# A change to a kernel

A Trainium2 kernel in raw Bass. Each change is traced through the code before it is run; then its result is given, and at the end why.

## The inputs

From the reference program:

~~~python
D_MODEL = 1024
BATCH = 1
SEQ = 256
DEPTH = 1
GRID_W = 64
CTX_LEN = 256
EPS = 1e-6
ROPE_THETA = 10000.0
Q_BLOCK = 128
DIFF_HEADS = 4
DIFF_HEAD_DIM = 64
DIFF_V_DIM = 2 * DIFF_HEAD_DIM
DIFF_WIDTH = DIFF_HEADS * DIFF_V_DIM
DIFF_SCALE = DIFF_HEAD_DIM ** -0.5
MLA_HEADS = 4
MLA_NOPE = 128
MLA_ROPE = 64
MLA_V = 128
MLA_Q_RANK = 256
MLA_KV_RANK = 128
MLA_WIDTH = MLA_HEADS * MLA_V
MLA_SCALE = (MLA_NOPE + MLA_ROPE) ** -0.5
MIX_WIDTH = DIFF_WIDTH + MLA_WIDTH
ROPE_PAIRS = DIFF_HEAD_DIM // 4
IN_SPLITS = (DIFF_HEADS * 2 * DIFF_HEAD_DIM,
             DIFF_HEADS * 2 * DIFF_HEAD_DIM,
             DIFF_HEADS * DIFF_V_DIM,
             MLA_Q_RANK,
             MLA_KV_RANK,
             MLA_ROPE)
IN_COLS = sum(IN_SPLITS)
N_EXPERTS = 32
TOP_K = 4
D_FF = 1024
SWIGLU_LIMIT = 7.0
SWIGLU_ALPHA = 1.702
MOE_BLOCK = 128
PLE_DIM = 256
MIX_WIDTH_2 = D_MODEL
POOL_WIDTH = MIX_WIDTH_2 // 2
POOL_WINDOWS = (2, 4, 8, 16)
N_POOL_GROUPS = len(POOL_WINDOWS)
def setup_inputs(seed=0):
    out = dict(first_inputs(seed))
    for name, value in second_inputs(seed + 1).items():
        if name != "x":
            out[name + "_2"] = value
    return out
def setup_inputs(seed=0):
    import zlib
    import numpy as np
    out = dict(_drawn_inputs(seed))
    spreads = {}
    factors = {'attn_norm_w': 3.856,
     'q_norm_w': 8.0,
     'kv_norm_w': 8.0,
     'lambda_q1': 4.064,
     'lambda_q2': 64.0,
     'lambda_k2': 3.886,
     'subln_w': 12.773,
     'router_b': 26.702,
     'b1': 28.535,
     'b2': 35.641,
     'attn_sinks_2': 5.295,
     'ln1_b_2': 2.892,
     'ln2_b_2': 3.158,
     'b_ple_gate_2': 8.0,
     'ffn_norm_w': 4.26}
    for name, (base, spread) in spreads.items():
        noise = np.random.default_rng([zlib.crc32(name.encode()), seed]).standard_normal(out[name].shape)
        drawn = base * np.exp(spread * noise) if base else spread * noise
        out[name] = __import__('jax').numpy.asarray(drawn.astype(out[name].dtype))
    for name, factor in factors.items():
        out[name] = (out[name] * factor).astype(out[name].dtype)
    return out
~~~

## The kernel

This version passes the check below. Parts that the changes do not touch are left out, as marked.

~~~python
from contextlib import ExitStack
import concourse.bass as bass
from concourse import mybir
F32 = mybir.dt.float32
F32R = mybir.dt.float32r
I32 = mybir.dt.int32
U32 = mybir.dt.uint32
ALU = mybir.AluOpType
ACT = mybir.ActivationFunctionType
AX = mybir.AxisListType.X
P = 128
D = 1024
KD = D // P
T = 256
NT = T // P
EPS = 1e-6
H = 4
DQ, DK, DV, CQ, CKV, KR = 0, 512, 1024, 1536, 1792, 1920
IN_COLS = 1984
Q_RANK, KV_RANK, NOPE, ROPE = 256, 128, 128, 64
# ... lines 21 to 23 left out
KEYS = 2 * T
# ... lines 25 to 28 left out
ROUNDS = T // CAP
# ... lines 30 to 37 left out
SLOTS = 12
SLOT = 2048
ADA0 = [("ada0", k) for k in range(KD)]
W_IN = [("w_in", k) for k in range(KD)]
# ... lines 42 to 50 left out
assert PAIR_CHUNKS == 2 * SLOTS
# ... lines 52 to 54 left out
CHUNK = {c: n for n, c in enumerate(FRONT)}
CHUNK.update({c: N_FRONT + N_MOE + n for n, c in enumerate(BACK)})
ROUNDED = 4
BACK_SLOTS = SLOTS - ROUNDED
# ... lines 59 to 68 left out
SPLIT_BY_POOL = list(range(AHEAD)) + [SPLIT.index(("w_out2", 0)), SPLIT.index(("w_out2", 2))]
# ... lines 70 to 73 left out
FREED_BY_PAIR = [(n % SLOTS, n) for n in range(N_BEFORE - SLOTS, N_BEFORE) if n % SLOTS < BACK_SLOTS]
SLOT_OF, USE_OF, AFTER = {}, {}, {}
for _c, _n in CHUNK.items():
    if _n < N_BEFORE:
        SLOT_OF[_c], USE_OF[_c], AFTER[_c] = _n % SLOTS, _n // SLOTS + 1, _n - SLOTS + 1
    else:
        _m = _n - N_BEFORE
        _s, _last = FREED_BY_PAIR[_m % BACK_SLOTS]
# ... lines 82 to 87 stand in the diff
        AFTER[_c] = N_PROJ
FRONT_TILES = (
# ... lines 90 to 96 stand in the diff
PRODUCTS_IN_STEP = {4: [0], 5: [1], 6: [2], 7: [3], 8: [4], 9: [5, 6], 10: [7]}
def second_order(n_units):
    order = []
    for i in range(n_units + 3):
        steps = [("score", i), ("turn", i - 2), ("value", i - 3)]
        if i == 1:
            steps.insert(1, ("pool", 0))
# ... lines 104 to 138 left out
GATES = [(0, 0, 512), (0, 512, 1024), (1, 0, 512), (1, 512, 768), (1, 768, 1024)]
def place_tiles():
    held, at = [0] * 8, {}
    def put(name, bank):
        at[name] = (bank, held[bank])
        held[bank] += 1
    for part in (FRONT_TILES, BACK_TILES):
        for n, name in enumerate(part):
# ... lines 147 to 149 left out
    for n, name in enumerate(SECOND_TILES):
# ... lines 151 to 153 left out
    for n, name in enumerate([f"wide{t}_{c}" for t in range(NT) for c in range(2)]):
# ... lines 155 to 164 left out
def build(nc, a, out):
    with ExitStack() as ctx:
# ... lines 167 to 174 left out
        def over(name, shape, place, skip=0):
            return nc.alloc_sbuf_tensor_at(name, shape, F32, offset=address[place] + 4 * skip)
        sems, count = {}, {}
        def sem(name):
            if name not in sems:
                sems[name] = ctx.enter_context(nc.semaphore(name))
                count[name] = 0
            return sems[name]
        banks = [ctx.enter_context(nc.psum_tensor(f"bank{i}", [P, 512], F32)) for i in range(8)]
        ring = sb("ring", [P, SLOTS, SLOT])
        ident = sb("ident", [P, P])
        ones = sb("ones", [P, P])
        xc = sb("xc", [P, 4, D])
        xn = sb("xn", [P, 4, D])
        hT = sb("hT", [P, KD, KEYS])
# ... lines 190 to 192 left out
        vecT = sb("vecT", [P, 16])
        mrows = sb("mrows", [P, 3, 512])
        modT = sb("modT", [P, 2, 16])
        scol = sb("scol", [P, 2, KD])
        lamv = sb("lamv", [P, 4, 64])
        lam = sb("lam", [P, 8])
        rope_cos = sb("rope_cos", [P, NT, 64])
        rope_sin = sb("rope_sin", [P, NT, 32])
# ... lines 201 to 206 left out
        cq = sb("cq", [P, NT, Q_RANK])
        ckv = sb("ckv", [P, 4, KV_RANK])
        kr = sb("kr", [P, 4, 2, ROPE])
        dkT = xc[:, 0:2, :].rearrange("p a (h k) -> p (a h) k", h=2)
        dqT = sb("dqT", [P, H, T])
        cqT = cq[:]
        ckvT = ckv[:].rearrange("p t c -> p (t c)")
        krT = kr[:].rearrange("p t a c -> p (t a c)")
# ... lines 215 to 241 left out
        iota_s = mrows[:, 0, P:P + CAP]
        below = mrows[:, 0, 0:P]
# ... lines 244 to 249 left out
        b1raw = hT[0:2 * E, 0:4, :].rearrange("p k c -> p (k c)")
        b2raw = dqT[0:2 * E, :, :].rearrange("p h t -> p (h t)")
        ahead_i = ropet[0:2 * E, 1, 320:320 + P].bitcast(I32)
        evens_i = ropet[0:2 * E, 1, 448:448 + PAIRS].bitcast(I32)
        ahead = lamv[0:2 * E, 0:2, :].rearrange("p a c -> p (a c)")
        evens = lamv[0:2 * E, 2, 0:PAIRS]
        out2 = o[:, 0, :]
        gs = mrows[:, 1:3, :].rearrange("p a n -> p (a n)")
# ... lines 258 to 262 left out
        ln2g, ln2b = xc[:, 0, :], xc[:, 1, :]
        bands = hT[:, 4:8, :].rearrange("p g (k t) -> p g k t", k=NT)
        w_pool = cq[:].rearrange("p t (g c) -> p (t g) c", g=2)
# ... lines 266 to 269 left out
        x2 = xc[:, 2:4, :]
# ... lines 271 to 275 left out
        k2T = sq[:, 0:KVH * T].rearrange("p (h t) -> p h t", h=KVH)
# ... lines 277 to 286 left out
        pick = over("pick", [2 * E, P], "csig")
        b1rows = over("b1rows", [2 * E, 2 * FF], "dv")
        b2rows = over("b2rows", [2 * E, D], "xc")
        w_hi = over("w_hi", [P, ROUNDED, SLOT], "ring", BACK_SLOTS * SLOT)
        qkv_hi = over("qkv_hi", [P, KD, QKV[1] - QKV[0]], "ring", BACK_SLOTS * SLOT)
        slopes = over("slopes", [P, QH, P], "dqT")
        ones_r = over("ones_r", [P, P], "mrows", P + CAP)
        sink_hi = over("sink_hi", [P, QH], "mrows", 2 * P + CAP)
        sink_parts = over("sink_parts", [P, 2, QH], "mrows", 2 * P + CAP + QH)
        sink_rows = over("sink_rows", [P, QH, 2], "mrows", 2 * P + CAP + 3 * QH)
        masks = [over("mask0", [P, P + 2], "rope_cos"), over("mask1", [P, 2 * P], "cT")]
        w_lo = over("w_lo", [P, BACK_SLOTS, SLOT], "ring")
# ... lines 299 to 305 stand in the diff
        x_lo = over("x_lo", [P, KD, T], "hT")
        h_lo = over("h_lo", [P, KD, T], "hT", 4 * KEYS)
        wide_hi = over("wide_hi", [P, HELD, 512], "hT")
        wide_lo_a = over("wide_lo_a", [P, 512], "hT", HELD * 512)
        wide_lo_b = over("wide_lo_b", [P, 2, 512], "dk", 2 * 512)
        wide_lo = [wide_lo_a[:], wide_lo_b[:, 0, :], wide_lo_b[:, 1, :]]
        gate_hi_a = over("gate_hi_a", [P, 2, SLOT], "bc")
        gate_hi_b = over("gate_hi_b", [P, SLOT], "sq")
        gate_hi_c = over("gate_hi_c", [P, SLOT], "cq")
        gate_z = hT[:, 0:4, :]
        tile_at = place_tiles()
        def full(name):
            return sem(f"bank_full{tile_at[name][0]}")
        def drained(name):
            return sem(f"bank_drained{tile_at[name][0]}")
        def use(name):
            return tile_at[name][1]
        def bank(name):
            return banks[tile_at[name][0]]
        def claim(pe, name):
            if use(name):
                pe.wait_ge(drained(name), use(name))
            return bank(name)
        def take(eng, name):
            eng.wait_ge(full(name), use(name) + 1)
            return bank(name)
        def wait_read(eng, name):
            eng.wait_ge(drained(name), use(name) + 1)
        def stepper(eng, link):
            def step(ins, name=None, tile=None, wait=True):
                if tile is not None:
                    s, v = drained(tile), use(tile) + 1
                else:
                    s = sem(name or link)
                    count[name or link] += 1
                    v = count[name or link]
                ins.then_inc(s, 1)
                if wait:
                    eng.wait_ge(s, v)
            return step
        def ring_wait(eng, chunk):
            eng.wait_ge(sem(f"landed{SLOT_OF[chunk]}"), 16 * USE_OF[chunk])
        def slot(chunk):
            return ring[:, SLOT_OF[chunk], :]
        def used_wait(eng, chunk):
            kind, k = chunk
            if kind == "w_ple":
                eng.wait_ge(full("ple1_1"), use("ple1_1") + 1)
            elif kind == "ff1":
                eng.wait_ge(full(f"part{k}"), use(f"part{k}") + 1)
            elif kind == "ff2" and k < 15:
                eng.wait_ge(sem("wide_used"), k + 1)
            elif chunk == ("ff2", 15):
                eng.wait_ge(full("wide1_1"), use("wide1_1") + 1)
            elif chunk == ("w_out2", 3):
                eng.wait_ge(full("wo21_1"), use("wo21_1") + 1)
            elif chunk == ("w_in2", 7):
# ... lines 363 to 371 stand in the diff
            gate_homes = [gate_hi_a[:, 0, :], gate_hi_a[:, 1, :], gate_hi_b[:], gate_hi_c[:]]
            kind, j = SPLIT[n]
            if kind == "w_in2":
                return qkv_hi[:, j, :]
            if kind == "w_in2u":
                return w_lo[:, SLOT_OF["w_in2", j], IN2:IN2 + POOLED[1]]
            return gate_homes[j] if kind == "gate" else w_hi[:, IN_RING_HI.index(SPLIT[n]) % ROUNDED, :]
        def of_ring(n):
            kind, j = SPLIT[n]
            cols = {"w_in2": QKV, "w_in2u": POOLED}.get(kind, (0, SLOT))
            return ("w_in2", j) if kind == "w_in2u" else (kind, j), slice(*cols)
        def round_weights(act, n):
# ... lines 384 to 387 left out
            act.activation(hi_of(n).bitcast(F32R), slot(chunk)[:, cols], ACT.Copy).then_inc(sem("w_rounded"), 1)
        def rest_of_weights(eng, n):
            chunk, cols = of_ring(n)
            eng.wait_ge(sem("w_rounded"), n + 1)
            eng.tensor_tensor(w_lo[:, SLOT_OF[chunk], cols].bitcast(F32R), slot(chunk)[:, cols], hi_of(n), ALU.subtract)\
                .then_inc(sem("w_split_pool" if n in SPLIT_BY_POOL else "w_split"), 1)
        def split_weights(pe, part):
# ... lines 395 to 400 left out
            return (hi_of(n).bitcast(F32R), w_lo[:, SLOT_OF[chunk], cols].bitcast(F32R))
        def source(kind, k):
            if kind[:3] == "ada":
                t = int(kind[3])
                return a["w_ada"][0, k * P:(k + 1) * P, t * SLOT:(t + 1) * SLOT], slice(0, SLOT), None
            if kind == "w_in":
                return a["w_in"][0, k * P:(k + 1) * P, :], slice(0, IN_COLS), None
# ... lines 408 to 413 left out
            if kind == "ff1":
                return a["w_ff1_2"][0, :, k * 256:(k + 1) * 256].rearrange("(k p) n -> p k n", p=P), slice(0, SLOT), KD
            pairs = {"w_out2": "w_out_2", "ff2": "w_ff2_2", "w_ple": "w_ple_2", "gate": "w_ple_gate_2"}
            if kind in pairs:
                return (a[pairs[kind]][0, k * 2 * P:(k + 1) * 2 * P, :].rearrange("(k p) n -> p k n", p=P),
                        slice(0, SLOT), 2)
            if kind == "w_out":
                return a["w_out"][0, k * 2 * P:(k + 1) * 2 * P, :].rearrange("(k p) n -> p k n", p=P), slice(0, SLOT), 2
        def load_chunk(sp, chunk):
            src, cols, parts = source(*chunk)
            dst = slot(chunk)[:, cols]
# ... lines 425 to 431 left out
            sp.dma_start(dst, src).then_inc(sem(f"landed{SLOT_OF[chunk]}"), 16)
# ... lines 433 to 464 left out
        def sp_overflow(sp):
            count_ = load_most(sp)
            with sp.If(count_ > CAP):
                sp.wait_ge(sem("ring_freed"), N_FRONT + N_MOE)
                for r in range(1, ROUNDS):
                    with sp.If(count_ > r * CAP):
                        with sp.Fori(0, PAIRS) as pair:
                            pair_loads(sp, pair + (r - 1) * PAIRS, pair, OVER)
                        sp.wait_ge(moe("ring_freed", OVER), SLOTS + r * N_MOE)
        def block_landed(pe, n, i, which):
            pe.wait_ge(moe(f"block_landed{block_slot(i) // 2}", which), (n * 2 + (2 * i // SLOTS + 1)) * 16)
# ... lines 476 to 487 left out
        def hidden(pe, n, which):
            pe.wait_ge(moe("xt_read", which), n + 1)
            for k in range(KD):
                at = k // 2 * 2
# ... lines 492 to 562 left out
        def act_rest(act, n, which):
# ... lines 564 to 569 left out
            act.activation(selgT, banks[SHARE_BANK][:, 0:T], ACT.Copy).then_inc(moe("share_read", which), 1)
# ... lines 571 to 618 left out
        def _(sp):
            sp.dma_start(xc[:, 0:2, :], a["ctx"][0].rearrange("(t p) d -> p t d", p=P)).then_inc(sem("ctx_in"), 16)
            sp.dma_start(xc[:, 2:4, :], a["x"][0].rearrange("(t p) d -> p t d", p=P)).then_inc(sem("x_in"), 16)
# ... lines 622 to 628 left out
            for n, (t, lo, hi) in enumerate(GATES):
                sp.wait_ge(sem("out_done"), n + 1)
                sp.dma_start(out[0, t * P:(t + 1) * P, lo:hi], x2[:, t, lo:hi]).then_inc(sem("stored"), 16)
            sp.wait_ge(sem("stored"), 16 * len(GATES))
        @block.gpsimd
        def _(pool):
            step = stepper(pool, "pool_link")
            step(pool.memset(ident[:], 0.0))
            step(pool.affine_select(out=ident[:], in_=ident[:], compare_op=ALU.not_equal, fill=1.0, base=0,
                                    pattern=[[-1, P]], channel_multiplier=1), "consts")
            step(pool.memset(ones[:], 1.0), "consts")
# ... lines 640 to 650 stand in the diff
            step(pool.memset(below, 1.0))
            step(pool.affine_select(out=below, in_=below, compare_op=ALU.is_gt, fill=0.0, base=0,
                                    pattern=[[1, P]], channel_multiplier=-1), "below_done")
            step(pool.iota(iota_i, pattern=[[1, CAP]], base=0, channel_multiplier=0), "iota_done")
            for at in (0, E):
                step(pool.iota(ahead_i[at:at + E, :], pattern=[[-1, 2], [0, CAP]], base=0, channel_multiplier=1), "iota_done")
            step(pool.iota(evens_i, pattern=[[2, PAIRS]], base=0, channel_multiplier=0), "iota_done")
            wait_read(pool, "wo1_1")
            for at in (0, E):
                pool.dma_start(b1raw[at:at + E, :], a["b1"][0]).then_inc(sem("bias_in"), 16)
                pool.dma_start(b2raw[at:at + E, :], a["b2"][0]).then_inc(sem("bias_in"), 16)
            pool.wait_ge(sem("hf_done"), 2 * NT)
            for dst, name in ((final_w, "final_norm_w"), (ln1g, "ln1_g_2"), (ln1b, "ln1_b_2")):
                src = a[name] if name != "final_norm_w" else a[name].rearrange("(a n) -> a n", a=1)
                pool.dma_start(dst, src.broadcast_to([P, D])).then_inc(sem("norm_in"), 16)
# ... lines 666 to 668 left out
            pool.dma_start(sinks, a["attn_sinks_2"].broadcast_to([P, QH])).then_inc(sem("mix_in"), 16)
# ... lines 670 to 672 left out
            for h in range(QH):
                step(pool.tensor_scalar(slopes[:, h, :].bitcast(F32R), ident[:], SLOPES[h], None, ALU.mult), "consts")
            pool.wait_ge(sem("mix_in"), 80)
            for blk in range(NT):
# ... lines 677 to 679 left out
                step(pool.tensor_scalar(ends.bitcast(F32R), ident[:, 0:1] if blk else ident[:, 0:2], 0.0, None, ALU.mult),
# ... lines 681 to 685 left out
            step(pool.tensor_tensor(sink_parts[:, 1, :], sinks, sink_hi[:], ALU.subtract), "consts")
            for i, part in enumerate((sink_hi[:], sink_parts[:, 1, :])):
                step(pool.tensor_tensor(sink_parts[:, i, :], part, ident[:, i:i + 1].broadcast_to([P, QH]), ALU.mult), "consts")
# ... lines 689 to 693 left out
            pool.dma_start(ln2g, a["ln2_g_2"].broadcast_to([P, D])).then_inc(sem("norm2_in"), 16)
            pool.dma_start(ln2b, a["ln2_b_2"].broadcast_to([P, D])).then_inc(sem("norm2_in"), 16)
            pool.dma_start(b_gate, a["b_ple_gate_2"].broadcast_to([P, D])).then_inc(sem("b_gate_in"), 16)
# ... lines 697 to 699 left out
        def _(act):
            step = stepper(act, "act_link")
            def load(dst, src, name, inc=16):
                act.dma_start(dst, src).then_inc(sem(name), 16)
            load(small[0:8, :], a["c"][0].rearrange("(r n) -> r n", n=P), "c_in")
            load(small[8:16, :], a["c_ctx"].rearrange("(r n) -> r n", n=P), "c_in")
            load(small[32:40, :], a["attn_norm_w"][0].rearrange("(r n) -> r n", n=P), "vec_in")
            load(small[40:42, :], a["q_norm_w"][0].rearrange("(r n) -> r n", n=P), "vec_in")
            load(small[42:43, :], a["kv_norm_w"][0].rearrange("(r n) -> r n", n=P), "vec_in")
            load(small[43:44, :], a["subln_w"][0].rearrange("(r n) -> r n", n=P), "vec_in")
            load(small[44:48, :], a["pool_scale_2"][0].rearrange("(r n) -> r n", n=P), "vec_in")
            act.wait_ge(sem("c_in"), 16 * 2)
            step(act.activation(csig[:], small[0:16, :], ACT.Sigmoid), "csig_done")
            act.wait_ge(sem("ctx_in"), 16)
            for t in range(4):
                if t == 2:
                    act.wait_ge(sem("x_in"), 16)
# ... lines 717 to 726 stand in the diff
            for k in range(SPLIT_FROM, KD):
# ... lines 728 to 738 stand in the diff
            for t in range(4):
                if t == 2:
                    act.wait_ge(sem("ms_done"), 2)
                    step(act.activation(stat[:, 24:30], stat[:, 18:24], ACT.Sqrt), "root_done")
                if t < 2:
                    step(act.activation(dk[:, t, :], take(act, f"proj{t}_1")[:], ACT.Copy), tile=f"proj{t}_1")
                step(act.activation(dv[:, t, :], take(act, f"proj{t}_2")[:], ACT.Copy), tile=f"proj{t}_2")
            for h in range(H):
                b = take(act, f"dkT{h}")
                step(act.activation(dkT[:, h, :], b[:], ACT.Copy), tile=f"dkT{h}")
            for j in range(2):
                b = take(act, f"dqT{j}")
                step(act.activation(dqT[:, 2 * j:2 * j + 2, :], b[:].rearrange("p (h t) -> p h t", h=2),
                                    ACT.Copy, scale=DIFF_SCALE), tile=f"dqT{j}")
            for j in range(2):
                b = take(act, f"qnope{j}")
                if j == 0:
                    act.wait_ge(full("proj3_2"), use("proj3_2") + 1)
                    load(bc[:, 2, :], a["ffn_norm_w"].broadcast_to([P, D]), "ffnw_in")
                step(act.activation(qnT[:, 2 * j:2 * j + 2, :], b[:].rearrange("p (h t) -> p h t", h=2),
                                    ACT.Copy, scale=MLA_SCALE), tile=f"qnope{j}")
            act.wait_ge(full("proj3_2"), use("proj3_2") + 1)
            for h in range(H):
                b = take(act, f"knope{h}")
                step(act.activation(knT[:, h, :], b[:], ACT.Copy), tile=f"knope{h}")
            for what, u in skewed_order(len(UNITS)):
                kind, h, t = UNITS[u]
                if what == "score":
                    for c in range(2 if kind == "d" else 1):
                        b = take(act, f"s{u}_{c}")
                        act.wait_ge(sem("neg_max"), max_no(u, c))
                        if u >= 2 and c == 0:
                            act.wait_ge(full(f"pT{u - 2}"), use(f"pT{u - 2}") + 1)
                        step(act.activation(prob[:, u % 2, c, :], b[:], ACT.Exp, bias=psum_sum[:, u, c:c + 1],
                                            accum_out=psum_sum[:, u, 2 + c:3 + c]), tile=f"s{u}_{c}")
                elif what == "turn":
                    b = take(act, f"pT{u}")
                    if u >= 2:
                        act.wait_ge(full(f"av{u - 2}"), use(f"av{u - 2}") + 1)
                    step(act.activation(probT[:, u % 2, :], b[:], ACT.Copy), tile=f"pT{u}")
# ... lines 779 to 781 left out
            for j in (2, 3):
                b = take(act, f"mixT{j}")
                step(act.activation(mixT[:, 2 * j:2 * j + 2, :], b[:].rearrange("p (k t) -> p k t", k=2), ACT.Copy),
                     tile=f"mixT{j}")
            act.wait_ge(sem("x1_done"), 2)
            step(act.activation(xn[:, 0, :], xc[:, 2, :], ACT.Square, accum_out=stat[:, 0:1]), "ss2_done")
            act.wait_ge(sem("ms_done"), 4)
            step(act.activation(stat[:, 4:5], stat[:, 2:3], ACT.Sqrt), "root_done")
            def feed_forward_turned(t):
                for j in range(4):
                    b = take(act, f"hfT{t}_{j}")
                    step(act.activation(hfT[:, 2 * j:2 * j + 2, t * P:(t + 1) * P],
                                        b[:, 0:2 * P].rearrange("p (k t) -> p k t", k=2), ACT.Copy), tile=f"hfT{t}_{j}")
# ... lines 795 to 808 left out
            for rows, raw in ((b1rows, b1raw), (b2rows, b2raw)):
                step(act.activation(rows[:].bitcast(F32R), raw, ACT.Copy), "bias_rounded", wait=False)
# ... lines 811 to 839 left out
            def rounded(name, dst, k=2):
                b = take(act, name)
                step(act.activation(dst.bitcast(F32R), b[:].rearrange("p (k t) -> p k t", k=k), ACT.Copy), "tile_rounded",
                     wait=False)
# ... lines 844 to 860 left out
            for what, u in second_order(len(UNITS2)):
                h, blk = UNITS2[u]
                w = 2 * P if blk else P + 1
                if what == "score":
                    if u >= 4:
                        act.wait_ge(full(f"tw{u - 4}"), use(f"tw{u - 4}") + 1)
# ... lines 867 to 894 left out
            for j in range(16):
# ... lines 896 to 902 left out
                step(act.activation(wide_hi[:, j % HELD, :].bitcast(F32R), wide[:, j % 2, :], ACT.Copy), "wide_rounded",
                     wait=False)
# ... lines 905 to 915 left out
            for i in range(2):
                b = take(act, f"gate1_{1 + i}")
                step(act.activation(gate_z[:, 3, i * 256:(i + 1) * 256], b[:, 0:256], ACT.Sigmoid), "gate_done", wait=False)
        @block.vector
        def _(dve):
# ... lines 921 to 931 left out
            for t in range(4):
                step(V.tensor_scalar(xn[:, t, :], xc[:, t, :], stat[:, 12 + t:13 + t], None, ALU.mult), "xn_done",
                     wait=t == 3)
            step(V.tensor_copy(vecT[:], take(dve, "vecT")[:, 0:16]), tile="vecT")
            b = take(dve, "ada0")
            dve.wait_ge(sem("bada0_in"), 32)
            step(V.tensor_tensor(mrows[:, 0, :], b[:], mrows[:, 0, :], ALU.add), tile="ada0")
            b = take(dve, "modT")[:].rearrange("p (b q r) -> p r q b", b=4, q=4)
            for i in range(2):
                step(V.tensor_copy(modT[:, i, :].rearrange("p (q b) -> p q b", q=4), b[:, i]),
                     tile="modT" if i else None)
            for i in range(2):
                step(V.scalar_tensor_tensor(out=scol[:, i, :], in0=modT[:, i, 8:16], scalar=1.0, in1=vecT[:, 0:8],
                                            op0=ALU.add, op1=ALU.mult))
            def modulate(k):
                wait_read(dve, f"hT{k}")
                for i in (1, 0):
                    at = hT[:, k, 0:T] if i else hT[:, k, T:KEYS]
                    step(V.tensor_scalar(at, at, scol[:, i, k:k + 1], modT[:, i, k:k + 1], ALU.mult, ALU.add),
                         "hT_done", wait=False)
            for k in range(SPLIT_FROM + 1):
                modulate(k)
            for k in range(SPLIT_FROM, KD):
                if k + 1 < KD:
                    modulate(k + 1)
# ... lines 957 to 966 stand in the diff
            for n in range(2):
                step(V.tensor_tensor_reduce(lamv[:, 2 * n, :], lamv[:, 2 * n, :], lamv[:, 2 * n + 1, :], 1.0, 0.0,
                                            ALU.mult, ALU.add, lam[:, n:n + 1]), "lam_sums" if n else None)
            dve.wait_ge(sem("lam_exp"), 1)
            step(V.tensor_tensor(lam[:, 4:5], lam[:, 3:4], lam[:, 2:3], ALU.subtract))
            step(V.tensor_scalar(lam[:, 5:6], lam[:, 4:5], -LAM_INIT, None, ALU.add))
            def rotate(dst, src, t, n, last):
                w = n * 64
                cos = rope_cos[:, t, :].unsqueeze(1).broadcast_to([P, n, 64])
# ... lines 976 to 979 left out
                for half in range(2):
                    for axis in range(2):
                        sin = rope_sin[:, t, axis * 16:axis * 16 + 16].unsqueeze(1).broadcast_to([P, n, 16])
                        step(V.tensor_tensor(r[:, axis::2, half, :], s[:, axis::2, 1 - half, :], sin, ALU.mult),
                             wait=half == 1 and axis == 1)
                o0 = ropet[:, 0, 0:w].rearrange("p (n f c) -> p n f c", f=2, c=16)
                d = dst.rearrange("p (n f c) -> p n f c", f=2, c=16)
                step(V.tensor_tensor(d[:, :, 0, :], o0[:, :, 0, :], r[:, :, 0, :], ALU.subtract))
                step(V.tensor_tensor(d[:, :, 1, :], o0[:, :, 1, :], r[:, :, 1, :], ALU.add), **last)
            dve.wait_ge(sem("rope_in"), 32)
            for t in range(4):
                name = f"proj{t}_3"
                b = take(dve, name)
                at = 0 if t < 2 else Q_RANK
                if t >= 2:
                    step(V.tensor_copy(cq[:, t - 2, :], b[:, 0:Q_RANK]))
                step(V.tensor_copy(ckv[:, t, :], b[:, at:at + KV_RANK]))
                krs = b[:, at + KV_RANK:at + KV_RANK + ROPE]
# ... lines 998 to 1005 left out
            for t in range(2):
                step(V.tensor_tensor_reduce(sq[:, 0:Q_RANK], cq[:, t, :], cq[:, t, :], 1.0, 0.0, ALU.mult, ALU.add,
# ... lines 1008 to 1011 left out
            step(V.reciprocal(stat[:, 30:36], stat[:, 24:30]))
            for t in range(4):
                step(V.tensor_scalar(ckv[:, t, :], ckv[:, t, :], stat[:, 30 + t:31 + t], None, ALU.mult), "lat_done")
            for t in range(2):
                step(V.tensor_scalar(cq[:, t, :], cq[:, t, :], stat[:, 34 + t:35 + t], None, ALU.mult), "lat_done")
            for t in (2, 3):
# ... lines 1018 to 1031 stand in the diff
            for t in range(4):
                b = take(dve, f"mv{t}")
                step(V.tensor_copy(mv[:, t, :], b[:]), tile=f"mv{t}")
            b = take(dve, "qrT")
            step(V.tensor_scalar(qrT, b[:].rearrange("p (j t) -> p j t", j=2), MLA_SCALE, None, ALU.mult), tile="qrT")
            for what, u in skewed_order(len(UNITS)):
                kind, h, t = UNITS[u]
# ... lines 1039 to 1042 left out
                elif what == "value":
                    b = take(dve, f"av{u}")
                    at = h * P + (0 if kind == "d" else 512)
                    step(V.tensor_scalar(o[:, t, at:at + P], b[:, 0:P], psum_sum[:, u, 4:5], None, ALU.mult),
                         tile=f"av{u}")
                if what == "mix":
                    last = f"s{u}_1" if kind == "d" else f"s{u}_0"
                    wait_read(dve, f"s{u}_0")
                    wait_read(dve, last)
# ... lines 1052 to 1061 left out
                if what == "value" and u == 9:
                    for t_ in range(NT):
                        for h_ in range(H):
                            n = t_ * H + h_
# ... lines 1066 to 1069 left out
                if what == "value" and u == 12:
                    dve.wait_ge(sem("root_done"), 3)
                    step(V.reciprocal(stat[:, 56:64], stat[:, 48:56]))
                    for t_ in range(NT):
                        heads = o[:, t_, 0:512].rearrange("p (h c) -> p h c", h=H)
                        by = stat[:, 56 + t_ * H:56 + t_ * H + H].unsqueeze(2).broadcast_to([P, H, P])
                        step(V.tensor_tensor(heads, heads, by, ALU.mult), "sub_done")
                    step(V.tensor_scalar(vecT[:, 11:12], vecT[:, 11:12], 1.0 - LAM_INIT, None, ALU.mult))
                if what == "value" and u == 3:
                    dve.wait_ge(sem("bada_in"), 64)
                    for i in (1, 2):
                        b = take(dve, f"ada{i}")
                        step(V.tensor_tensor(mrows[:, i, :], b[:], mrows[:, i, :], ALU.add), tile=f"ada{i}")
# ... lines 1083 to 1148 left out
            for n, (rows, raw) in enumerate(((b1rows, b1raw), (b2rows, b2raw))):
                dve.wait_ge(sem("bias_rounded"), n + 1)
                step(V.tensor_tensor(rows[E:2 * E, :].bitcast(F32R), raw[E:2 * E, :], rows[E:2 * E, :], ALU.subtract),
                     "bias_split", wait=False)
# ... lines 1153 to 1168 left out
            for t in range(NT):
# ... lines 1170 to 1173 left out
                for half in range(2):
                    cols = slice(half * 512, half * 512 + 512)
                    step(V.scalar_tensor_tensor(out=x2[:, t, cols], in0=x2[:, t, cols], scalar=stat[:, 6 + t:7 + t],
                                                in1=final_w[:, cols], op0=ALU.mult, op1=ALU.mult), "x2_done", wait=False)
# ... lines 1178 to 1198 left out
            for what, u in second_order(len(UNITS2)):
# ... lines 1200 to 1207 left out
                elif what == "turn":
                    b = take(dve, f"tw{u}")
                    if u >= 2:
                        dve.wait_ge(full(f"vw{u - 2}"), use(f"vw{u - 2}") + 1)
# ... lines 1212 to 1278 left out
            for n in range(6):
                if n < 3:
                    t, c = divmod(n, 2)
                    b = take(dve, f"gate{t}_{c}")
                    step(V.tensor_tensor(gate_z[:, n, :], b[:], b_gate[:, c * 512:(c + 1) * 512], ALU.add), "gate_in",
                         wait=False)
                if n >= 1:
                    t, lo, hi = GATES[n - 1]
                    z = gate_z[:, min(n - 1, 3), lo % 512:lo % 512 + hi - lo]
                    dve.wait_ge(sem("gate_done"), n)
                    step(V.tensor_tensor(z, z, ple[:, t, lo:hi], ALU.mult))
                    step(V.tensor_tensor(x2[:, t, lo:hi], x2[:, t, lo:hi], z, ALU.add), "out_done")
        @block.tensor
        def _(pe):
            def mm(out_, lhsT, rhs, first, last):
                return pe.matmul(out_, lhsT, rhs, start=first, stop=last, skip_group_check=True)
            def mm3(out_, lhsT, rhs, first, last):
                (ah, al), (bh, bl) = lhsT, rhs
                mm(out_, ah, bh, first, False)
                mm(out_, ah, bl, False, False)
                return mm(out_, al, bh, False, last)
# ... lines 1300 to 1303 left out
            pe.transpose(b[:, 0:16], small[0:16, :], ident[0:16, 0:16]).then_inc(full("cT"), 1)
            def ada(t, ks=range(KD)):
                name = f"ada{t}"
                b = claim(pe, name) if ks[0] == 0 else bank(name)
                for k in ks:
                    n = (name, k)
                    ring_wait(pe, n)
                    for q in range(4):
                        m = mm(b[32 * q:32 * q + 32, :], cT[:, k, :], slot(n)[:, q * 512:(q + 1) * 512],
# ... lines 1313 to 1315 left out
                if ks[-1] == KD - 1:
                    m.then_inc(full(name), 1)
                    pe.wait_ge(full(name), use(name) + 1)
# ... lines 1319 to 1321 left out
            for k in range(KD):
                b = claim(pe, f"hT{k}")
                for t in range(4):
                    m = pe.transpose(b[:, t * P:(t + 1) * P], xn[:, t, k * P:(k + 1) * P], ident[:])
                m.then_inc(full(f"hT{k}"), 1)
            ada(0, range(0, 4))
            pe.wait_ge(sem("vec_in"), 16 * 5)
            b = claim(pe, "vecT")
            pe.transpose(b[:, 0:16], small[32:48, :], ident[32:48, 32:48]).then_inc(full("vecT"), 1)
            ada(0, range(4, KD))
            wait_read(pe, "ada0")
            b = claim(pe, "modT")
# ... lines 1334 to 1348 stand in the diff
                    ring_wait(pe, ("w_in", k))
                    pe.wait_ge(sem("hT_done"), 2 * k + 2)
# ... lines 1351 to 1363 stand in the diff
            wait_read(pe, "proj0_1")
            wait_read(pe, "proj1_1")
            wait_read(pe, "proj2_1")
            wait_read(pe, "proj3_1")
            for h in range(H):
                b = claim(pe, f"dkT{h}")
                for t in range(4):
                    m = pe.transpose(b[:, t * P:(t + 1) * P], dk[:, t, h * P:(h + 1) * P], ident[:])
                m.then_inc(full(f"dkT{h}"), 1)
            wait_read(pe, "proj2_0")
            wait_read(pe, "proj3_0")
            for j in range(2):
                b = claim(pe, f"dqT{j}")
                for hh in range(2):
                    for t in range(NT):
                        h = 2 * j + hh
# ... lines 1380 to 1385 stand in the diff
            m.then_inc(full("ckvT"), 1)
            pe.wait_ge(sem("kr_done"), 4)
            b = claim(pe, "krT")
# ... lines 1389 to 1399 stand in the diff
            wait_read(pe, "cqT")
            b = claim(pe, "qrope")
            for t in range(NT):
                for k in range(2):
                    m = mm(b[:, t * 256:(t + 1) * 256], cqT[:, k, t * P:(t + 1) * P], wq[:, k, :, NOPE:NOPE + ROPE],
                           k == 0, k == 1)
            m.then_inc(full("qrope"), 1)
            for j in range(2):
                b = claim(pe, f"qnope{j}")
                for hh in range(2):
                    for k in range(2):
                        m = mm(b[:, hh * T:(hh + 1) * T], wq[:, k, 2 * j + hh, 0:NOPE], cqT[:, k, :], k == 0, k == 1)
                m.then_inc(full(f"qnope{j}"), 1)
            pe.wait_ge(full("qnope1"), use("qnope1") + 1)
# ... lines 1414 to 1416 left out
            wkv = slot(nk)[:, 0:1024].rearrange("p (h c) -> p h c", h=H)
            wait_read(pe, "ckvT")
            for h in range(H):
                b = claim(pe, f"knope{h}")
                mm(b[:], wkv[:, h, 0:NOPE], ckvT, True, True).then_inc(full(f"knope{h}"), 1)
            for t in range(4):
                b = claim(pe, f"mv{t}")
                m = mm(b[:], ckvT[:, t * P:(t + 1) * P], wkv[:, :, NOPE:2 * NOPE], True, True)
                m.then_inc(full(f"mv{t}"), 1)
            pe.wait_ge(full("mv3"), use("mv3") + 1)
# ... lines 1427 to 1429 left out
            for j in range(2):
                for t in range(NT):
                    m = pe.transpose(b[:, j * T + t * P:j * T + (t + 1) * P], qr[:, t, j * P:(j + 1) * P], ident[:])
            m.then_inc(full("qrT"), 1)
            for what, u in skewed_order(len(UNITS)):
                kind, h, t = UNITS[u]
                if what == "score" and kind == "d":
                    if u == 0:
                        for x in ("dkT3", "dqT1", "proj3_2", "proj2_2", "proj1_2", "proj0_2"):
                            wait_read(pe, x)
                    for c in range(2):
                        b = claim(pe, f"s{u}_{c}")
                        rows = slice(64 * c, 64 * c + 64)
                        mm(b[:], dqT[rows, h, t * P:(t + 1) * P], dkT[rows, h, :], True, True)\
                            .then_inc(full(f"s{u}_{c}"), 1)
                elif what == "score":
                    if UNITS[u - 1][0] == "d":
                        for x in ("knope3", "qnope1", "krT", "qrT", "mv3"):
# ... lines 1448 to 1450 left out
                    mm(b[:], qnT[:, h, t * P:(t + 1) * P], knT[:, h, :], True, False)
                    mm(b[:], qrT[rows, h // 2, t * P:(t + 1) * P], krT[rows, :], False, True)\
# ... lines 1453 to 1508 left out
            for t in range(NT):
# ... lines 1510 to 1516 left out
                if t == 0:
                    pe.wait_ge(full("wo1_1"), use("wo1_1") + 1)
# ... lines 1519 to 1525 left out
                mm(b[:, 0:E], ones[0:1, :], rb[:], False, True).then_inc(full(f"logits{t}"), 1)
# ... lines 1527 to 1539 left out
            mm(b[:, 2 * E:3 * E], ones[:], chosen[:, 1, :], False, True).then_inc(full("rank"), 1)
# ... lines 1541 to 1549 left out
            pe.sem_inc(moe("ring_freed", OVER), SLOTS)
# ... lines 1551 to 1632 left out
            for what, u in second_order(len(UNITS2)):
                h, blk = UNITS2[u]
                w = 2 * P if blk else P + 1
                if what == "score":
# ... lines 1637 to 1642 left out
                    for i in range(2):
                        rows = slice(HD * i, HD * i + HD)
                        mm(b[i][:, 1:w], q2T[rows, h, blk * P:(blk + 1) * P], k2T[rows, h // 2, blk:blk + w - 1], False, True)                            .then_inc(full(f"sw{u}_{i}"), 1)
                elif what == "turn":
# ... lines 1647 to 1649 left out
                    for i in range(2):
                        for n in range(blk + 1):
                            at = i * T + (n * P if blk else 1)
# ... lines 1653 to 1655 left out
                elif what == "value":
# ... lines 1657 to 1660 left out
                    for i in range(2):
                        for n in range(blk + 1):
                            at = (i * (blk + 1) + n) * P
# ... lines 1664 to 1740 left out
            def wide_sum(j, tokens):
# ... lines 1742 to 1744 left out
                for t in tokens:
                    for c in range(2):
                        for kk in range(2):
                            at = kk * T + t * P
# ... lines 1749 to 1790 left out
def shape_tables():
# ... lines 1792 to 1802 left out
    for g, w in enumerate((2, 4, 8, 16)):
        for t in range(T):
            lo = max(t + 1 - w, 0)
# ... lines 1806 to 1827 left out
~~~

## The check

Each version is built for the chip and then run in the instruction-level simulator with its race detector on. The run must end, and the outputs must be finite and agree with the reference within bounds. A version can fail by a data race, a semaphore race, a deadlock, NaN or inf, wrong values, a read of memory that it has not written, or a refusal by the build. The simulator fills memory that was never written with NaN and refuses most reads of bytes that still belong to an earlier tile. The race detector takes semaphore waits and drains, with what follows from them, as order. Queue order serves between TensorE's matmuls and transposes, except in the row-tile case below; on another engine it does not order a compute instruction's write after an earlier compute instruction's read, whatever the distance. It also counts as data races, when nothing orders them, two engines on one PSUM bank and 32-partition quadrant, reads included; two matmuls from different row tiles of one tiling mode into one bank and quadrant; and two Pool instructions in which different Q7 cores both read or both write the same 16 partitions, the cores being counted from each operand's start partition. A wait on an engine's compute instruction covers its earlier compute instructions. Most reads of SBUF or PSUM bytes last written under another tensor's name are refused, padding included.

## Change 1, to the kernel above

~~~diff
--- before.py
+++ after.py
@@ -82,6 +82,7 @@
         SLOT_OF[_c], USE_OF[_c] = _s, len(range(_s, N_FRONT, SLOTS)) + _m // BACK_SLOTS + 1
         AFTER[_c] = _last + 1
 SPLIT_FROM = 2
+HALVES = [(0, SLOT // 2), (SLOT // 2, IN_COLS)]
 N_PROJ = CHUNK[("w_in", KD - 1)] + 1
 for _c, _n in CHUNK.items():
     if N_PROJ <= _n < N_PROJ + SLOTS - KD:
@@ -90,7 +91,7 @@
     ["cT"] + [f"hT{k}" for k in range(KD)] + ["vecT", "ada0", "modT"]
     + [f"proj{t}_{c}" for t in range(2) for c in (1, 2, 3)]
     + ["proj2_3", "proj3_3"] + [f"proj{t}_{c}" for t in (2, 3) for c in (0, 1, 2)]
-    + [f"dkT{h}" for h in range(H)] + ["dqT0", "dqT1"] + ["ckvT", "krT", "cqT"]
+    + [f"dkT{h}" for h in range(H)] + ["dqT0", "dqT1"] + ["cqT", "ckvT", "krT"]
     + ["qrope", "qnope0", "qnope1"] + [f"knope{h}" for h in range(H)] + [f"mv{t}" for t in range(4)] + ["qrT"]
 )
 UNITS = [("d", h, t) for h in range(H) for t in range(NT)] + [("m", h, t) for h in range(H) for t in range(NT)]
@@ -299,7 +300,10 @@
         first_spare = N_PROJ % SLOTS
         in_hi_a = over("in_hi_a", [P, SLOTS - KD, SLOT], "ring", first_spare * SLOT)
         in_hi_b = over("in_hi_b", [P, 2, SLOT], "bc")
-        in_lo = {k: over(f"in_lo{k}", [P, SLOT], "ring", SLOT_OF["w_in", k] * SLOT) for k in range(SPLIT_FROM, KD)}
+        in_hi_c = over("in_hi_c", [P, SLOT], "xc")
+        in_hi_d = over("in_hi_d", [P, SLOT // 2], "dqT")
+        in_hi_e = over("in_hi_e", [P, SLOT // 2], "mrows", 512)
+        in_lo = {k: over(f"in_lo{k}", [P, SLOT], "ring", SLOT_OF["w_in", k] * SLOT) for k in range(KD)}
         tok_hi = over("tok_hi", [P, KD, KEYS], "xn")
         tok_lo = over("tok_lo", [P, KD, KEYS], "hT")
         x_hi = over("x_hi", [P, KD, T], "xn", 2 * D)
@@ -363,9 +367,13 @@
                 eng.wait_ge(full("in1_0"), use("in1_0") + 1)
             else:
                 eng.wait_ge(sem("ring_freed"), CHUNK[chunk] + 1)
-        def in_hi(k):
+        def in_hi(k, lo, hi):
+            if k == 0:
+                return in_hi_d[:, lo:hi] if hi <= SLOT // 2 else in_hi_e[:, lo - SLOT // 2:hi - SLOT // 2]
+            if k == 1:
+                return in_hi_c[:, lo:hi]
             n = k - SPLIT_FROM
-            return in_hi_a[:, n, 0:IN_COLS] if n < SLOTS - KD else in_hi_b[:, n - (SLOTS - KD), 0:IN_COLS]
+            return in_hi_a[:, n, lo:hi] if n < SLOTS - KD else in_hi_b[:, n - (SLOTS - KD), lo:hi]
         def splits_at(j):
             return [SPLIT.index(c) for c in SPLIT_IN_BLOCK[j]]
         def hi_of(n):
@@ -640,11 +648,21 @@
             step(pool.memset(cT[:], 0.0), "consts")
             step(pool.memset(mrows[:], 0.0), "consts")
             step(pool.tensor_scalar(not_first, ident[:, 0:1], -1.0, 1.0, ALU.mult, ALU.add), "consts")
-            for t in range(3):
+            def load_biases(t):
                 for i in range(2):
                     src = a["b_ada"][0, t * SLOT:(t + 1) * SLOT].rearrange("(q n) -> q n", q=4)
                     pool.dma_start(mrows[i:97 + i:32, t, :], src).then_inc(sem("bada_in" if t else "bada0_in"), 16)
+            load_biases(0)
             pool.dma_start(rb[:], a["router_b"]).then_inc(sem("router_in"), 16)
+            wait_read(pool, "modT")
+            for n, name in enumerate(("lambda_q1", "lambda_k1", "lambda_q2", "lambda_k2")):
+                pool.dma_start(lamv[:, n, :], a[name].broadcast_to([P, 64])).then_inc(sem("lam_in"), 16)
+            pool.dma_start(rope_cos[:], a["rope_cos"].rearrange("(t p) c -> p t c", p=P)).then_inc(sem("rope_in"), 16)
+            pool.dma_start(rope_sin[:], a["rope_sin"].rearrange("(t p) c -> p t c", p=P)).then_inc(sem("rope_in"), 16)
+            pool.wait_ge(full("proj3_2"), use("proj3_2") + 1)
+            step(pool.memset(mrows[:, 1:3, :], 0.0))
+            for t in (1, 2):
+                load_biases(t)
             wait_read(pool, "mixT0")
             pool.dma_start(rw.rearrange("p (k r) e -> p k r e", r=2), a["router_w"][0].rearrange("(k p r) e -> p k r e", p=P, r=2)).then_inc(sem("router_in"), 16)
             pool.wait_ge(sem("x1_done"), 4)
@@ -717,10 +735,6 @@
                 step(act.activation(sq[:], xc[:, t, :], ACT.Square, accum_out=stat[:, t:t + 1]), "ss_done")
             act.wait_ge(sem("ms_done"), 1)
             step(act.activation(stat[:, 8:12], stat[:, 4:8], ACT.Sqrt), "root_done")
-            for n, name in enumerate(("lambda_q1", "lambda_k1", "lambda_q2", "lambda_k2")):
-                load(lamv[:, n, :], a[name].broadcast_to([P, 64]), "lam_in")
-            load(rope_cos[:], a["rope_cos"].rearrange("(t p) c -> p t c", p=P), "rope_in")
-            load(rope_sin[:], a["rope_sin"].rearrange("(t p) c -> p t c", p=P), "rope_in")
             for k in range(KD):
                 b = take(act, f"hT{k}")
                 step(act.activation(hT[:, k, :], b[:], ACT.Copy), tile=f"hT{k}")
@@ -728,11 +742,16 @@
                 if k == SPLIT_FROM:
                     act.wait_ge(sem("ring_freed"), KD)
                 ring_wait(act, ("w_in", k))
-                step(act.activation(in_hi(k).bitcast(F32R), slot(("w_in", k))[:, 0:IN_COLS], ACT.Copy), "in_rounded",
-                     wait=False)
+                step(act.activation(in_hi(k, 0, IN_COLS).bitcast(F32R), slot(("w_in", k))[:, 0:IN_COLS], ACT.Copy),
+                     "in_rounded", wait=False)
                 act.wait_ge(sem("hT_done"), 2 * k + 2)
                 if k == SPLIT_FROM:
                     act.wait_ge(full("hT7"), use("hT7") + 1)
+                step(act.activation(tok_hi[:, k, :].bitcast(F32R), hT[:, k, :], ACT.Copy), "in_rounded", wait=False)
+            for k in range(SPLIT_FROM):
+                for lo, hi in HALVES if k == 0 else [(0, IN_COLS)]:
+                    step(act.activation(in_hi(k, lo, hi).bitcast(F32R), slot(("w_in", k))[:, lo:hi], ACT.Copy), "in_rounded",
+                         wait=False)
                 step(act.activation(tok_hi[:, k, :].bitcast(F32R), hT[:, k, :], ACT.Copy), "in_rounded", wait=False)
             act.wait_ge(sem("lam_sums"), 1)
             step(act.activation(lam[:, 2:4], lam[:, 0:2], ACT.Exp), "lam_exp")
@@ -957,10 +976,22 @@
                 n = 2 * (k - SPLIT_FROM)
                 w = slot(("w_in", k))[:, 0:IN_COLS]
                 dve.wait_ge(sem("in_rounded"), n + 1)
-                step(V.tensor_tensor(in_lo[k][:, 0:IN_COLS].bitcast(F32R), w, in_hi(k), ALU.subtract),
+                step(V.tensor_tensor(in_lo[k][:, 0:IN_COLS].bitcast(F32R), w, in_hi(k, 0, IN_COLS), ALU.subtract),
                      "in_split", wait=False)
                 dve.wait_ge(sem("in_rounded"), n + 2)
                 dve.wait_ge(sem("hT_done"), 2 * k + 2)
+                step(V.tensor_tensor(tok_lo[:, k, :].bitcast(F32R), hT[:, k, :], tok_hi[:, k, :], ALU.subtract),
+                     "in_split", wait=False)
+            dve.wait_ge(sem("first_used"), 1)
+            at = 2 * (KD - SPLIT_FROM)
+            for k in range(SPLIT_FROM):
+                for lo, hi in HALVES if k == 0 else [(0, IN_COLS)]:
+                    at += 1
+                    dve.wait_ge(sem("in_rounded"), at)
+                    step(V.tensor_tensor(in_lo[k][:, lo:hi].bitcast(F32R), slot(("w_in", k))[:, lo:hi], in_hi(k, lo, hi),
+                                         ALU.subtract), "in_split", wait=False)
+                at += 1
+                dve.wait_ge(sem("in_rounded"), at)
                 step(V.tensor_tensor(tok_lo[:, k, :].bitcast(F32R), hT[:, k, :], tok_hi[:, k, :], ALU.subtract),
                      "in_split", wait=False)
             dve.wait_ge(sem("lam_in"), 64)
@@ -1018,14 +1049,14 @@
                 for c in range(2):
                     name = f"proj{t}_{c}"
                     rotate((dq[:, t - 2, :] if c == 0 else dk[:, t, :]), take(dve, name)[:], t - 2, 8, {"tile": name})
+            b = take(dve, "cqT")
+            for k in range(2):
+                step(V.tensor_scalar(cqT[:, k, :], b[:, k * T:(k + 1) * T], vecT[:, 8 + k:9 + k], None, ALU.mult),
+                     tile="cqT" if k else None)
             b = take(dve, "ckvT")
             step(V.tensor_scalar(ckvT, b[:], vecT[:, 10:11], None, ALU.mult), tile="ckvT")
             b = take(dve, "krT")
             step(V.tensor_copy(krT, b[:]), tile="krT")
-            b = take(dve, "cqT")
-            for k in range(2):
-                step(V.tensor_scalar(cqT[:, k, :], b[:, k * T:(k + 1) * T], vecT[:, 8 + k:9 + k], None, ALU.mult),
-                     tile="cqT" if k else None)
             b = take(dve, "qrope")
             for t in range(NT):
                 rotate(qr[:, t, :], b[:, t * 256:(t + 1) * 256], t, H, {"tile": "qrope"} if t else {})
@@ -1334,15 +1365,15 @@
             for blk in range(4):
                 m = pe.transpose(b[:, blk * P:(blk + 1) * P], mrows[:, 0, blk * P:(blk + 1) * P], ident[:])
             m.then_inc(full("modT"), 1)
-            def proj(b, t, c, k):
+            def proj(b, t, c, k, whole, first, last):
                 lo = 512 * c if c < 3 else (CKV if t < 2 else CQ)
                 hi = 512 * (c + 1) if c < 3 else IN_COLS
                 out_ = b[:, 0:hi - lo]
-                if k < SPLIT_FROM:
-                    return mm(out_, hT[:, k, t * P:(t + 1) * P], slot(("w_in", k))[:, lo:hi], k == 0, False)
-                w = (in_hi(k)[:, lo:hi], in_lo[k][:, lo:hi])
+                if whole:
+                    return mm(out_, hT[:, k, t * P:(t + 1) * P], slot(("w_in", k))[:, lo:hi], first, last)
+                w = (in_hi(k, lo, hi), in_lo[k][:, lo:hi])
                 return mm3(out_, [v[:, k, t * P:(t + 1) * P].bitcast(F32R) for v in (tok_hi, tok_lo)],
-                           [v.bitcast(F32R) for v in w], False, k == KD - 1)
+                           [v.bitcast(F32R) for v in w], first, last)
             of_ctx = {(t, c): claim(pe, f"proj{t}_{c}") for t in range(2) for c in (1, 2, 3)}
             for k in range(KD):
                 if k < SPLIT_FROM:
@@ -1351,13 +1382,18 @@
                 else:
                     pe.wait_ge(sem("in_split"), 2 * (k - SPLIT_FROM) + 2)
                 for (t, c), b in of_ctx.items():
-                    m = proj(b, t, c, k)
+                    m = proj(b, t, c, k, k < SPLIT_FROM, k == 0, k == KD - 1)
                     if k == KD - 1:
                         m.then_inc(full(f"proj{t}_{c}"), 1)
+                if k == SPLIT_FROM - 1:
+                    m.then_inc(sem("first_used"), 1)
             for t, c in [(2, 3), (3, 3)] + [(t, c) for t in (2, 3) for c in range(3)]:
                 b = claim(pe, f"proj{t}_{c}")
-                for k in range(KD):
-                    m = proj(b, t, c, k)
+                late = list(range(SPLIT_FROM))
+                for k in list(range(SPLIT_FROM, KD)) + late:
+                    if (t, c) == (2, 3) and k == 0:
+                        pe.wait_ge(sem("in_split"), 2 * KD + 1)
+                    m = proj(b, t, c, k, False, k == SPLIT_FROM, k == late[-1])
                 m.then_inc(full(f"proj{t}_{c}"), 1)
             pe.wait_ge(full("proj3_2"), use("proj3_2") + 1)
             pe.sem_inc(freed, KD)
@@ -1380,6 +1416,11 @@
                         m = pe.transpose(b[:, hh * T + t * P:hh * T + (t + 1) * P], dq[:, t, h * P:(h + 1) * P], ident[:])
                 m.then_inc(full(f"dqT{j}"), 1)
             pe.wait_ge(sem("lat_done"), 6)
+            b = claim(pe, "cqT")
+            for k in range(2):
+                for t in range(NT):
+                    m = pe.transpose(b[:, k * T + t * P:k * T + (t + 1) * P], cq[:, t, k * P:(k + 1) * P], ident[:])
+            m.then_inc(full("cqT"), 1)
             b = claim(pe, "ckvT")
             for t in range(4):
                 m = pe.transpose(b[:, t * P:(t + 1) * P], ckv[:, t, :], ident[:])
@@ -1389,11 +1430,6 @@
             for t in range(4):
                 m = pe.transpose(b[:, t * P:(t + 1) * P], kr[:, t, :, :].rearrange("p a c -> p (a c)"), ident[:])
             m.then_inc(full("krT"), 1)
-            b = claim(pe, "cqT")
-            for k in range(2):
-                for t in range(NT):
-                    m = pe.transpose(b[:, k * T + t * P:k * T + (t + 1) * P], cq[:, t, k * P:(k + 1) * P], ident[:])
-            m.then_inc(full("cqT"), 1)
             nq = ("w_uq", 0)
             ring_wait(pe, nq)
             wq = slot(nq)[:, 0:2 * 768].rearrange("p (k h c) -> p k h c", k=2, h=H)
~~~

### Trace

1. Diff in order, no judgement.
 - `HALVES` = (0,1024), (1024,1984).
 - `FRONT_TILES`: `cqT` moves ahead of `ckvT`, `krT`.
 - New overlays: `in_hi_c` on `xc` (2048 floats), `in_hi_d` on `dqT` (1024), `in_hi_e` on `mrows` from 512 (1024); `in_lo` for every k.
 - `in_hi(k, lo, hi)` takes columns.
 - Pool: bias loads 1 and 2 move behind `proj3_2`, with a new memset; the `lamv` and rope loads arrive from ScalarE's queue.
 - ScalarE: those loads go; a late loop rounds chunks 0 and 1.
 - VectorE: waits `first_used`, then a late split; `cqT` drain moves up.
 - TensorE: `proj` gets `whole, first, last`; `first_used` added; x-token products use split operands in order 2..7, 0, 1; `cqT` transposes move up.

2. Do the late counters meet? ScalarE's main loop makes 2 increments of `in_rounded` for each of 6 k: 12. The late loop adds 3 for k=0 (two halves, tokens) and 2 for k=1: 17. VectorE starts with `at = 12`, waits 13, 14, 15, then 16, 17, and gives `in_split` the same 17. TensorE waits `2 * KD + 1` = 17. The numbers agree.

3. Do the column pieces fit? For k=0, columns 0:512 and 512:1024 go to `in_hi_d`. 1024:1536 becomes 0:512 of `in_hi_e`, and 1536:1984 becomes 512:960. The last 64 floats are neither written nor read. k=1 fits its 2048 floats in `in_hi_c`. No call asks for `in_hi(0, 0, IN_COLS)`. Operands are written through `bitcast(F32R)` before F32R matmuls. Indexing closes.

4. Does accumulation start once per tile? `k == SPLIT_FROM` gives `first` at k=2, and `mm3` puts it on its first product only. `k == late[-1]` is k=1. Context tiles keep k=0 as first and k=7 as last. This closes.

5. Are the raw operands destroyed while TensorE reads them? `in_lo[0]`, `in_lo[1]` overwrite ring slots 8 and 9 (w_in is chunk 8 onward, 12 slots), and `tok_lo` overwrites `hT[:, 0:2]`. VectorE waits `first_used`, attached to the last context matmul at k=1, and the Trainium skill states that matmuls complete in program order. ScalarE's reads of the same bytes are covered by `in_rounded`. The next loads into slots 8 and 9 need `ring_freed` 9 and 10, which the printed `sem_inc(freed, KD)` after `proj3_2` supplies. Reads are protected from later writes.

6. Are the overlay homes free? `xc[:, 0:2]` is read by the norm scaling on VectorE. ScalarE has waited for `full("hT7")`, whose transposes consumed `xn`, so those reads are over. `dkT` and `dqT` copies follow transposes issued after every projection. `mrows[:, 1:3]` was cleared before the `bada0` loads, which VectorE awaited before `hT_done`, so the write of `in_hi_e` is ordered after that memset. After `full("proj3_2")` Pool clears the region again under `mrows`, with a step wait, then issues four DMAs: 64, the value VectorE awaits at `bada_in`. `tok_hi[:, 0:2]` lies on `xn`, again behind `hT7`. These homes close on printed lines.

7. Can the moved loads block? Pool waits `modT` drained, which needs only `bada0_in`, issued earlier. `lam_in` reaches 64 and `rope_in` 32. `proj3_2` depends on splits, not on Pool's later loads. VectorE waits `first_used` after its main splits, while TensorE needs only `hT_done` 4 for k=0, 1. No cycle appears.

8. Does the `cqT` reorder agree everywhere? Tile list, TensorE claims and VectorE takes all run cqT, ckvT, krT. TensorE waits `lat_done` 6 before any. `cqT` overwrites `cq` only after `full("cqT")`, which follows all four transposes. This closes.

9. Who orders the landing of chunks 0 and 1 before ScalarE's new reads? The new line is `act.activation(in_hi(k, lo, hi).bitcast(F32R), slot(("w_in", k))[:, lo:hi], ACT.Copy)` for k=0 and 1. In the main loop `ring_wait(act, ("w_in", k))` runs for k=2..7, on `landed10`, `landed11`, `landed0` to `landed3`. The late loop has no `ring_wait`, so nothing there names `landed8` or `landed9`.

10. Does an indirect chain reach ScalarE? TensorE performs `ring_wait` on chunks 0 and 1 in the context projection, and its first signal after them is `first_used`, awaited by VectorE alone. VectorE's `hT_done` increments come from `modulate`, whose last call, k=7, precedes that wait; they carry no knowledge of slots 8 and 9. `ring_freed >= KD` comes from `ada0` and `full("hT7")` from transposes, both issued by TensorE before its w_in waits. No path exists.

11. Could the later landings imply the earlier ones? All w_in loads go out through `sp.dma_start`, each slot with its own semaphore. The Trainium skill says completion is not FIFO per issuing engine and that the ordering an author has is the DMA's own completion semaphore. It also says a semaphore increment lands after earlier writes of that same SDMA engine, so with every load on 16 engines the bytes would probably be there. The detector, however, takes semaphore waits and what follows from them. Lines 425 to 431 of `load_chunk` are left out; nothing printed makes chunk 2's issue wait for chunk 0's landing.

12. Weighing. Counters, overlays, accumulation and bank order close. The open access is ScalarE's read of ring slots 8 and 9 against the DMA writes of w_in 0 and 1: it is unordered on every schedule by the printed lines, though the data would likely have arrived in time. The forecast is a data race reported there, with doubt only over how the detector treats loads of one queue.

Verdict before the run: it fails with a data race (chance of passing: 36 in 100).

### Result

The version passed the check. It also gave the right result on a Trainium2 chip.

## Why change 1 passed

A near version read memory that it had not written, or went out of bounds:

~~~text
RuntimeError: Attempt to read data for sbuf tensor mrows (id: 16) accessed memory that's potentially conflicting with
  - in_hi_e_66 (line 177, 
~~~

From that version to this one:

~~~diff
--- before.py
+++ after.py
@@ -661,4 +661,5 @@
             pool.dma_start(rope_sin[:], a["rope_sin"].rearrange("(t p) c -> p t c", p=P)).then_inc(sem("rope_in"), 16)
             pool.wait_ge(full("proj3_2"), use("proj3_2") + 1)
+            step(pool.memset(mrows[:, 1:3, :], 0.0))
             for t in (1, 2):
                 load_biases(t)
~~~

The easiest place to break is `mrows[:, 1:3, :]`. The new `in_hi_e` lies over it from float 512, and ScalarE writes 960 of those 1024 floats on all 128 partitions under that name. The later `load_biases(t)` calls for t = 1, 2 write only partitions `i:97 + i:32`, eight per t. VectorE then reads every partition in `V.tensor_tensor(mrows[:, i, :], b[:], mrows[:, i, :], ALU.add)`.

The added `step(pool.memset(mrows[:, 1:3, :], 0.0))` rewrites the whole region under `mrows` first. It stands behind `full("proj3_2")`, so the matmuls have finished with `in_hi_e`; `step` waits for it before the four DMAs; and `bada_in` at 64 covers those DMAs. The near version lacks only this line, and its message names `mrows` against `in_hi_e`; likely the reader is that addition. The deciding rule is the check's: most reads of bytes last written under another tensor's name are refused.

The late ScalarE reads of w_in 0 and 1 have no `ring_wait` of their own. The Trainium skill's DMA page says a semaphore increment lands after every earlier write of its SDMA engine. If SP issues in chunk order and each load uses 16 engines, `landed10` at 16 implies the earlier two landed. That this is what the detector credits is likely, not shown.

The trace in hindsight. Steps 10 and 12 went wrong; step 9 is right that the late loop has no `ring_wait` and names neither `landed8` nor `landed9`. Step 10 ends "No path exists", and step 12 calls the reads "unordered on every schedule". The assumption was that a landing counts only through the semaphore of its own slot. Yet ScalarE runs `ring_wait(act, ("w_in", k))` for k=2 to 7 before the late loop. Step 11 itself cited the strongly ordered increment, found that the bytes "would probably be there", and then set that aside. The page's non-FIFO warning concerns a later DMA on fewer engines; the printed w_in source is 128 rows by `IN_COLS`, which gives 16 engines if the omitted part of `load_chunk` does not reshape it.

Step 6 noted the memset under `mrows` and its waits, but not why it is needed: the loads fill eight partitions per t while the addition reads 128. `mrows[i:97 + i:32, t, :]` beside `mrows[:, i, :]` shows it. The remaining counts hold: 12 + 5 = 17, and 64 for `bada_in`.

To carry over. When a temporary tensor is laid over a zeroed buffer that is later filled on only some partitions but read on all, check that the whole buffer is rewritten under its own name after the temporary's last read. Before calling a DMA read unordered, check whether a wait on a later load of the same queue over the same 16 engines already covers it.
